# A change to a kernel

A Trainium2 kernel in Tile. Each change is traced through the code before it is run; then its result is given, and at the end why.

## The inputs

From the reference program:

~~~python
D_MODEL = 1024
BATCH = 1
SEQ = 512
DEPTH = 1
GRID_W = 64
CTX_LEN = 256
D_MIX = 2 * D_MODEL
SSD_WIDTH = D_MIX // 2
SSD_HEAD_DIM = 64
SSD_HEADS = SSD_WIDTH // SSD_HEAD_DIM
SSD_GROUPS = 2
SSD_HPG = SSD_HEADS // SSD_GROUPS
SSD_STATE = 128
SSD_CONV_CH = SSD_WIDTH + 2 * SSD_GROUPS * SSD_STATE
GDN_WIDTH = D_MIX - SSD_WIDTH
GDN_HEAD_DIM = 128
GDN_HEADS = GDN_WIDTH // GDN_HEAD_DIM
GDN_CONV_CH = 3 * GDN_WIDTH
N_DIR = 2
CONV_K = 5
CHUNK = 64
D_IN_PROJ = SSD_WIDTH + SSD_CONV_CH + N_DIR * SSD_HEADS + GDN_CONV_CH + GDN_WIDTH + 2 * N_DIR * GDN_HEADS
D_FF = ((8 * D_MODEL // 3 + 255) // 256) * 256
DEEPNORM_ALPHA = (2.0 * DEPTH) ** 0.25
DEEPNORM_BETA = (8.0 * DEPTH) ** -0.25
DT_MIN = 1e-3
DT_MAX = 1e-1
LN_EPS = 1e-5
RMS_EPS = 1e-6
kernel_name = "hymba_ssd_gdn_deepnorm_prefix_dit"
f32 = jnp.float32
_drawn_inputs = setup_inputs
def setup_inputs(seed: int = 0) -> dict:
    key = jax.random.key(seed)
    ks = iter(jax.random.split(key, 32))
    def nrm(shape, scale):
        return jax.random.normal(next(ks), shape, f32) * scale
    def dt_bias(shape):
        u = jax.random.uniform(next(ks), shape, f32)
        dt = jnp.exp(u * (math.log(DT_MAX) - math.log(DT_MIN)) + math.log(DT_MIN))
        return dt + jnp.log(-jnp.expm1(-dt))
    def a_log(shape):
        return jnp.log(jax.random.uniform(next(ks), shape, f32, 1.0, 16.0))
    L = DEPTH
    return {
        "x": nrm((BATCH, SEQ, D_MODEL), 1.0),
        "c": nrm((BATCH, D_MODEL), 1.0),
        "ctx": nrm((BATCH, CTX_LEN, D_MODEL), 1.0),
        "c_ctx": nrm((D_MODEL,), 1.0),
        "w_ada": nrm((L, D_MODEL, 6 * D_MODEL), D_MODEL ** -0.5),
        "b_ada": nrm((L, 6 * D_MODEL), 0.02),
        "w_in": nrm((L, D_MODEL, D_IN_PROJ), D_MODEL ** -0.5),
        "conv_w_ssd": nrm((L, CONV_K, SSD_CONV_CH), CONV_K ** -0.5),
        "conv_b_ssd": nrm((L, SSD_CONV_CH), 0.02),
        "dt_bias_ssd": dt_bias((L, N_DIR, SSD_HEADS)),
        "a_log_ssd": a_log((L, N_DIR, SSD_HEADS)),
        "d_skip_ssd": 1.0 + nrm((L, SSD_HEADS), 0.1),
        "norm_w_ssd": 1.0 + nrm((L, SSD_WIDTH), 0.1),
        "conv_w_gdn": nrm((L, CONV_K, GDN_CONV_CH), CONV_K ** -0.5),
        "dt_bias_gdn": dt_bias((L, N_DIR, GDN_HEADS)),
        "a_log_gdn": a_log((L, N_DIR, GDN_HEADS)),
        "norm_w_gdn": 1.0 + nrm((L, GDN_HEAD_DIM), 0.1),
        "w_out": nrm((L, D_MIX, D_MODEL), D_MIX ** -0.5 * DEEPNORM_BETA),
        "ln1_g": 1.0 + nrm((L, D_MODEL), 0.1),
        "ln1_b": nrm((L, D_MODEL), 0.02),
        "w_ffn_gate": nrm((L, D_MODEL, D_FF), D_MODEL ** -0.5),
        "w_ffn_up": nrm((L, D_MODEL, D_FF), D_MODEL ** -0.5),
        "w_ffn_down": nrm((L, D_FF, D_MODEL), D_FF ** -0.5 * DEEPNORM_BETA),
        "ln2_g": 1.0 + nrm((L, D_MODEL), 0.1),
        "ln2_b": nrm((L, D_MODEL), 0.02),
    }
def setup_inputs(seed=0):
    import zlib
    import numpy as np
    out = dict(_drawn_inputs(seed))
    spreads = {}
    factors = {'ctx': 3.531,
     'c_ctx': 2.747,
     'b_ada': 2.777,
     'conv_b_ssd': 8.0,
     'd_skip_ssd': 7.254,
     'norm_w_ssd': 2.721,
     'a_log_gdn': 12.173,
     'norm_w_gdn': 3.036,
     'ln1_b': 2.758,
     'ln2_b': 2.858}
    for name, (base, spread) in spreads.items():
        noise = np.random.default_rng([zlib.crc32(name.encode()), seed]).standard_normal(out[name].shape)
        drawn = base * np.exp(spread * noise) if base else spread * noise
        out[name] = __import__('jax').numpy.asarray(drawn.astype(out[name].dtype))
    for name, factor in factors.items():
        out[name] = (out[name] * factor).astype(out[name].dtype)
    return out
~~~

## The kernel

This version passes the check below. Parts that the changes do not touch are left out, as marked.

~~~python
import math
from contextlib import ExitStack
from itertools import chain
import concourse.bass as bass
import concourse.tile as tile
from concourse import mybir
from concourse._compat import with_exitstack
F32 = mybir.dt.float32
F32R = mybir.dt.float32r
AF = mybir.ActivationFunctionType
ALU = mybir.AluOpType
AX = mybir.AxisListType
D = 1024
SEQ = 512
CTX = 256
TOK = SEQ + CTX
KD = D // 128
DFF = 2816
KF = DFF // 128
# ... lines 20 to 33 left out
    ln1_g, ln1_b, w_ffn_gate, w_ffn_up, w_ffn_down, ln2_g, ln2_b, out, dump=None, stop=99,
):
    nc = tc.nc
    V, S, G, T = nc.vector, nc.scalar, nc.gpsimd, nc.tensor
    if dump is None:
        def dump(name, ap):
            pass
    const = ctx.enter_context(tc.tile_pool(name="const", bufs=1))
    wp = ctx.enter_context(tc.tile_pool(name="wp", bufs=2))
    dram = ctx.enter_context(tc.tile_pool(name="dram", bufs=1, space=bass.MemoryType.DRAM))
    mmps = ctx.enter_context(ExitStack())
    psm = mmps.enter_context(tc.tile_pool(name="psm", bufs=3, space=bass.MemoryType.PSUM))
    psa = mmps.enter_context(tc.tile_pool(name="psa", bufs=1, space=bass.MemoryType.PSUM))
    pst_ = mmps.enter_context(tc.tile_pool(name="pst_", bufs=1, space=bass.MemoryType.PSUM))
    psc = mmps.enter_context(tc.tile_pool(name="psc", bufs=1, space=bass.MemoryType.PSUM))
    def pa(shape, name):
        return psa.tile(shape, F32, tag="pa", name=name)
    def ptp(shape, name):
        return pst_.tile(shape, F32, tag="tp", name=name)
    def pch(shape, name, tag):
        return psc.tile(shape, F32, tag=tag, name=name)
    ident = const.tile([128, 128], F32, name="ident")
    G.memset(ident, 0.0)
    G.affine_select(out=ident, in_=ident, compare_op=ALU.not_equal, fill=1.0, base=0,
                    pattern=[[-1, 128]], channel_multiplier=1)
# ... lines 59 to 61 left out
        G.affine_select(out=t, in_=t, compare_op=ALU.is_ge, fill=fill, base=0,
                        pattern=[[1 if upper else -1, n]], channel_multiplier=-1 if upper else 1)
# ... lines 64 to 70 left out
    V.tensor_copy(out=grd64[0:64, 0, :], in_=grd_f[0:64, 0:64])
    V.tensor_copy(out=grd64[64:128, 0, :], in_=grd_b[64:128, 64:128])
    V.tensor_copy(out=grd64[0:64, 1, :], in_=grd_b[0:64, 0:64])
    V.tensor_copy(out=grd64[64:128, 1, :], in_=grd_f[64:128, 64:128])
    V.tensor_copy(out=grdA[0:64, :], in_=grd_f[0:64, 0:64])
    V.tensor_copy(out=grdA[64:128, :], in_=grd_f[64:128, 64:128])
    below = const.tile([128, 128], mybir.dt.uint8, name="below")
    V.tensor_scalar(out=below, in0=grd_f, scalar1=0.0, scalar2=None, op0=ALU.is_lt)
    mhalf = const.tile([128, 64], F32, name="mhalf")
    G.memset(mhalf, -0.5)
    mixer = ctx.enter_context(ExitStack())
    hstack = ctx.enter_context(ExitStack())
# ... lines 83 to 90 left out
    nw_ssd = vecs[:, 120:128]
    cw_gdn = vecs[:, 128:248].rearrange("p (s m) -> p s m", s=5)
    nw_gdn = vecs[:, 248:249]
    ln1c = vecs[:, 256:272].rearrange("p (a m) -> p a m", a=2)
    with tc.tile_pool(name="setup", bufs=1) as sp:
# ... lines 96 to 104 left out
        for t in range(6):
            src = x[0, t * 128:(t + 1) * 128, :] if t < 4 else ctxt[0, (t - 4) * 128:(t - 3) * 128, :]
# ... lines 107 to 120 left out
        V.tensor_copy(out=vecs[:, 0:249], in_=pv[:, 0:249])
        V.tensor_copy(out=vecs[:, 256:272], in_=pv[:, 256:272])
        xT = sp.tile([128, KD, TOK], F32, name="xT")
        for k in range(KD):
            pt = psm.tile([128, 512], F32, tag="mm", name="pt")
            pt2 = psm.tile([128, 256], F32, tag="mm", name="pt2")
            for t in range(6):
                dst = pt[:, t * 128:(t + 1) * 128] if t < 4 else pt2[:, (t - 4) * 128:(t - 3) * 128]
# ... lines 129 to 133 left out
        S.activation(out=s16, in_=c16, func=AF.Silu)
        pc = pa([128, 16], "pc")
        T.transpose(pc, s16, ident[0:16, 0:16])
        V.tensor_copy(out=sil, in_=pc)
        silc = const.tile([128, 8], F32, name="silc")
        V.tensor_copy(out=silc, in_=sil[:, 0:8])
# ... lines 140 to 151 left out
        V.tensor_tensor(out=mod.rearrange("p (g m) i -> p g m i", g=4),
                        in0=pmod.rearrange("p m (g r) -> p g m r", g=4)[:, :, :, 0:2],
                        in1=bada[:, 0:16].rearrange("p (g m) -> p g m", g=4).unsqueeze(3).to_broadcast([128, 4, 4, 2]),
                        op=ALU.add)
        V.tensor_scalar(out=mod[:, 8:16, :], in0=mod[:, 8:16, :], scalar1=1.0, scalar2=None, op0=ALU.add)
# ... lines 157 to 165 left out
    def load(src, kt=KD, n=128):
        w = wp.tile([128, kt, n], F32, tag="raw", bufs=3, name="raw")
        nc.sync.dma_start(out=w, in_=src)
        return w
    def split(raw, lo_eng):
        kt = raw.shape[1]
        n = raw.shape[2]
        hi = wp.tile([128, kt, n], F32R, tag="hi", bufs=2, name="hi")
        lo = wp.tile([128, kt, n], F32R, tag="lo", bufs=2, name="lo")
        S.copy(out=hi, in_=raw)
        lo_eng.tensor_tensor(out=lo, in0=raw, in1=hi.bitcast(F32), op=ALU.subtract)
        return hi, lo
    def mm3(ps, hi, lo, a_hi, a_lo, kt, first=True, last=True):
# ... lines 179 to 184 left out
    h_lat = ([hhi[:, k, 0:SEQ] for k in range(KD)], [hlo[:, k, 0:SEQ] for k in range(KD)])
    h_ctx = ([hhi[:, k, SEQ:TOK] for k in range(KD)], [hlo[:, k, SEQ:TOK] for k in range(KD)])
    def proj(raw, with_ctx, lo_eng=G):
        hi, lo = split(raw, lo_eng)
        pl = psm.tile([128, SEQ], F32, tag="mm", name="pl")
        mm3(pl, hi, lo, *h_lat, KD)
        pcx = None
        if with_ctx:
            pcx = psm.tile([128, CTX], F32, tag="mm", name="pcx")
# ... lines 194 to 201 stand in the diff
        s = src[:, 0:SEQ].rearrange("p (c t) -> p c t", t=64)
        op(d[:, 0:8:2, :], s[:, 0:4, :])
        for cc in range(4, 8):
            op(d[:, 2 * (7 - cc) + 1, :], s[:, cc, :])
        if with_ctx:
            d = dst[:, SEQ:TOK].rearrange("p (c t) -> p c t", t=64)
            s = src[:, SEQ:TOK].rearrange("p (c t) -> p c t", t=64)
# ... lines 209 to 228 left out
        S.activation(out=out, in_=in_, func=AF.Silu)
    def to_tok(srcT, nt, evac):
        for t0 in range(0, nt, 4):
            n = min(4, nt - t0)
            pt = ptp([128, n, 128], "ptok")
# ... lines 234 to 268 stand in the diff
        xtok, btok, bT, cT = r["xtok"], r["btok"], r["bT"], r["cT"]
# ... lines 270 to 283 stand in the diff
        V.tensor_tensor(out=cf, in0=cf, in1=bcv[:, 96 + 8 * g:104 + 8 * g].unsqueeze(1).to_broadcast([128, 4, 8]), op=ALU.add)
        yacc = r["yacc"] = sd.tile([128, 4, 512], F32, tag="yacc", name="yacc")
        for t in range(4):
            G.tensor_tensor(out=yacc[:, t, :].rearrange("p (h c) -> p h c", h=8), in0=x4[:, t], in1=b3(cf[:, t, :], 64), op=ALU.mult)
        cur = [None, None]
        orders = ([4, 5, 0, 1, 2, 3], [5, 4, 3, 2, 1, 0])
        for i in range(6):
# ... lines 291 to 297 stand in the diff
                                    in1=b3(eacs[:, d, t, hs], 64), op=ALU.mult)
                    G.tensor_tensor(out=yacc[:, t, :], in0=yacc[:, t, :], in1=yo, op=ALU.add)
                if i == 5:
                    continue
# ... lines 302 to 308 stand in the diff
                    S.copy(out=new, in_=pst)
                else:
                    V.tensor_tensor(out=new.rearrange("p (h c) -> p h c", h=8),
                                    in0=cur[d].rearrange("p (h c) -> p h c", h=8),
                                    in1=b3(decs[:, d, t, hs], 64), op=ALU.mult)
                    V.tensor_tensor(out=new, in0=new, in1=pst, op=ALU.add)
                cur[d] = new
            yield
    def ssd_intra(g, r):
        cbt, yacc = r["cbt"], r["yacc"]
        x4 = r["xtok"].rearrange("p t (h c) -> p t h c", h=8)
        hs = slice(8 * g, 8 * g + 8)
        msk = below.unsqueeze(1).to_broadcast([128, 8, 128])
        for t in range(4):
            rows_ = []
            for d in range(2):
                rb = sd.tile([128, 8, 128], F32, tag=f"rb{d}", bufs=2, name="rb")
                nc.sync.dma_start(out=rb.rearrange("p h l -> p (h l)"),
                                  in_=a_d[d, t, hs, :].rearrange("h l -> (h l)").unsqueeze(0).to_broadcast([128, 1024]))
                rows_.append(rb)
            rf, rb = rows_
            for j in range(8):
                S.activation(out=rf[:, j, :], in_=rf[:, j, :], func=AF.Identity, bias=nacs[:, t, 8 * g + j:8 * g + j + 1])
            G.tensor_tensor(out=rb, in0=rb, in1=b3(acs[:, 1, t, hs], 128), op=ALU.subtract)
            V.copy_predicated(rf, msk, rb)
            S.activation(out=rf, in_=rf, func=AF.Exp)
            V.tensor_tensor(out=rf, in0=rf, in1=cbt[:, t, :].unsqueeze(1).to_broadcast([128, 8, 128]), op=ALU.mult)
            G.tensor_tensor(out=rb, in0=rf, in1=b3(dtc[:, t, 16 + 8 * g:24 + 8 * g], 128), op=ALU.mult)
# ... lines 337 to 349 stand in the diff
            S.activation(out=zt[:, t, :], in_=yacc[:, t, :], func=AF.Square, accum_out=ss[:, t:t + 1])
        V.tensor_scalar(out=ss, in0=ss, scalar1=1.0 / 512, scalar2=RMS_EPS, op0=ALU.mult, op1=ALU.add)
        G.tensor_tensor(out=ss, in0=ss, in1=mhalf[:, 0:4], op=ALU.pow)
# ... lines 353 to 365 stand in the diff
    def perm_silu(acc, dlat, dctx):
        a = acc[:, 0:SEQ].rearrange("p (c t) -> p c t", t=64)
        silu(dlat[:, :, 0, :], a[:, 0:4, :])
        for cc in range(4, 8):
            silu(dlat[:, 7 - cc, 1, :], a[:, cc, :])
        if dctx is not None:
            a = acc[:, SEQ:TOK].rearrange("p (c t) -> p c t", t=64)
# ... lines 373 to 387 left out
    def gdn_proj(hg):
        for i in range(2):
            h = 2 * hg + i
            for nm, m in (("k", 8 + h), ("v", 16 + h), ("q", h)):
                pl, pcx = proj(load(win(QKV0 + 128 * m, 128)), nm != "q")
                acc = conv(pl, pcx, cw_gdn[:, :, m], None)
                src = cv.tile([128, 6, 128], F32, tag="chT", name="src")
                perm_silu(acc, halves(src[:, 0:4, :]), None if nm == "q" else halves(src[:, 4:6, :]))
                if nm == "q":
                    nc.scalar.dma_start(out=qT_d[h], in_=src[:, 0:4, :])
                    def ev(pt):
                        for j in range(4):
                            jk = cv.tile([128, 128], F32, tag="junk", bufs=1, name="jk")
                            S.activation(out=jk, in_=pt[:, j, :], func=AF.Square, accum_out=ssq[:, h, j:j + 1])
                    pairs_to_tok(src, 4, ev)
                else:
                    dst = cv.tile([128, 6, 128], F32, tag="dst", name="dst")
                    pairs_to_tok(src[:, 0:4, :], 4, lambda pt: S.copy(out=dst[:, 0:4, :], in_=pt))
                    pairs_to_tok(src[:, 4:6, :], 2, lambda pt: S.copy(out=dst[:, 4:6, :], in_=pt))
                    if nm == "k":
                        nc.scalar.dma_start(out=kT_d[h], in_=src)
                        for j in range(6):
                            jk = cv.tile([128, 128], F32, tag="junk", bufs=1, name="jk")
                            S.activation(out=jk, in_=dst[:, j, :], func=AF.Square, accum_out=ssk[:, h, j:j + 1])
                    nc.scalar.dma_start(out=(kt_d if nm == "k" else vt_d)[h], in_=dst)
                yield
    def gdn_load(hg):
        r = {"k": gp.tile([128, 2, 6, 128], F32, tag="kl", bufs=2, name="kl"),
             "q": gp.tile([128, 2, 4, 128], F32, tag="ql", bufs=2, name="ql")}
        nc.sync.dma_start(out=r["k"], in_=kT_d[2 * hg:2 * hg + 2].rearrange("h p j t -> p h j t"))
        nc.sync.dma_start(out=r["q"], in_=qT_d[2 * hg:2 * hg + 2].rearrange("h p j t -> p h j t"))
        return r
    def gdn_prep(hg, r):
# ... lines 421 to 424 left out
        V.tensor_scalar(out=sk, in0=sk, scalar1=RMS_EPS, scalar2=None, op0=ALU.add)
        G.tensor_tensor(out=r2, in0=sk, in1=mhalf[:, 0:12].rearrange("p (a b) -> p a b", a=2), op=ALU.pow)
        rb2 = r2.unsqueeze(2).to_broadcast([128, 2, 2, 6])
        beta = lb[:, 1, hs]
        c1 = gd.tile([128, 2, 2, 6], F32, tag="c1", bufs=2, name="c1")
# ... lines 430 to 432 left out
        V.tensor_tensor(out=c1, in0=rb2, in1=beta, op=ALU.mult)
        V.tensor_tensor(out=ee, in0=c1, in1=rb2, op=ALU.mult)
# ... lines 435 to 442 left out
        S.copy(out=er, in_=pe)
# ... lines 444 to 446 left out
        at = gd.tile([128, 32, 64], F32, tag="at", name="at")
# ... lines 448 to 452 left out
        V.tensor_tensor(out=a24, in0=a24, in1=b3(gsc[:, n0:n0 + 24], 64), op=ALU.subtract)
        V.tensor_tensor(out=a24, in0=a24, in1=grdA.unsqueeze(1).to_broadcast([128, 24, 64]), op=ALU.min)
# ... lines 455 to 464 left out
        S.activation(out=a24, in_=a24, func=AF.Exp)
        S.activation(out=qk, in_=qk, func=AF.Exp)
# ... lines 467 to 500 left out
        V.transpose(out=us.rearrange("p a b -> p b a"), in_=at[:, :, 0:32].rearrange("p n b -> p b n"))
# ... lines 502 to 512 left out
        V.transpose(out=rx.rearrange("p n b -> p b n"), in_=rr.rearrange("p a b -> p b a"))
        V.transpose(out=ry.rearrange("p n a -> p a n"), in_=rr)
# ... lines 515 to 517 left out
        for b0 in (0, 12):
            py = pa([128, 12, 32], "py1")
# ... lines 520 to 535 left out
            for ty in range(2):
                a, b = b0 + 6 * ty, b0 + 6 * ty + 6
                for hf in range(2):
                    s0, s1 = slice(64 * hf, 64 * hf + 32), slice(64 * hf + 32, 64 * hf + 64)
                    src = rx if ty == hf else ry
# ... lines 541 to 546 left out
        V.tensor_tensor(out=tt, in0=tt, in1=b3(c1.rearrange(fl), 64), op=ALU.mult)
        r["tt"] = tt.rearrange("p (h y j) t -> p h y j t", h=2, y=2)
        return r
    def gdn_chain(hg, r):
        n0 = 24 * hg
        hs = slice(2 * hg, 2 * hg + 2)
        oacc = gd.tile([128, 4, 2, 128], F32, tag="oacc", name="oacc")
# ... lines 554 to 556 left out
        lo, up = slice(0, 64), slice(64, 128)
        for si, (ty, j) in enumerate(STEPS):
# ... lines 559 to 590 left out
            for i in range(2):
                if not last:
                    if i == 0:
                        pDs = psc.tile([128, 2, 2, 128], F32, tag="pD", name="pD")
                    pD = pDs[:, i]
# ... lines 596 to 614 left out
            if lat and ty == Q_:
                G.tensor_tensor(out=oacc[:, j], in0=oacc[:, j], in1=oq, op=ALU.add)
        return oacc
    def gate_proj(h):
        pl, _ = proj(load(win(GATE0 + 128 * h, 128)), False)
        gT = cv.tile([128, 4, 128], F32, tag="chT", name="gT")
        perm_silu(pl, halves(gT), None)
        pt = ptp([128, 4, 128], "pgt")
        for j in range(4):
            T.transpose(pt[:, j, :], gT[:, j, :], ident)
# ... lines 625 to 631 stand in the diff
            for j in range(4):
                S.activation(out=jk, in_=oacc[:, j, i, :], func=AF.Square, accum_out=f[:, i, j:j + 1])
        fs = gd.tile([128, 2, 4], F32, tag="fs", name="fs")
        hs = slice(2 * hg, 2 * hg + 2)
        V.tensor_scalar(out=fs, in0=ssq[:, hs, :], scalar1=RMS_EPS, scalar2=128.0 * RMS_EPS, op0=ALU.add, op1=ALU.mult)
        V.scalar_tensor_tensor(out=f, in0=f, scalar=1.0 / 128, in1=fs, op0=ALU.mult, op1=ALU.add)
        G.tensor_tensor(out=f, in0=f, in1=mhalf[:, 0:8].rearrange("p (a b) -> p a b", a=2), op=ALU.pow)
        for i in range(2):
# ... lines 640 to 656 stand in the diff
            dump(f"yT{8 + h}", yT)
    def run(*gens):
        for g_ in gens:
            for _ in g_:
                pass
    def weave(*parts):
        live = [[0.5 / n, n, g_] for g_, n in parts]
        while live:
            e = min(live, key=lambda x_: x_[0])
            try:
                next(e[2])
# ... lines 668 to 675 stand in the diff
    cum_b = tri("cum_b", 1.0, 0.0, 128, False, sm)
    cumP = sm.tile([128, 128], F32, name="cumP")
    cumQ = sm.tile([128, 128], F32, name="cumQ")
    one_l = sm.tile([128, 128], F32, name="one_l")
    one_u = sm.tile([128, 128], F32, name="one_u")
    for t_ in (cumP, cumQ, one_l, one_u):
        G.memset(t_, 0.0)
    G.memset(one_l[0:64, :], 1.0)
    G.memset(one_u[64:128, :], 1.0)
    V.tensor_copy(out=cumP[0:64, 0:64], in_=cum_f[0:64, 0:64])
    V.tensor_copy(out=cumP[64:128, 64:128], in_=cum_b[64:128, 64:128])
    V.tensor_copy(out=cumQ[0:64, 0:64], in_=cum_b[0:64, 0:64])
    V.tensor_copy(out=cumQ[64:128, 64:128], in_=cum_f[64:128, 64:128])
    raws = wp.tile([128, KD, 128], F32, tag="raw", bufs=3, name="raws")
# ... lines 690 to 693 left out
    R = cv.tile([128, TOK], F32, tag="chT", name="R")[0:64]
    S.copy(out=R[:, 0:SEQ], in_=ps_l[0:64, :])
    V.tensor_copy(out=R[:, SEQ:TOK], in_=ps_c[0:64, :])
# ... lines 697 to 706 left out
    S.activation(out=aex, in_=bcv[:, 48:96], func=AF.Exp)
    V.tensor_scalar(out=aex, in0=aex, scalar1=-1.0, scalar2=None, op0=ALU.mult)
    Rp = cv.tile([128, TOK], F32, tag="chT", name="Rp")[0:64]
# ... lines 710 to 715 left out
    NS = 48
    xs_ = sm.tile([128, 6, NS], F32, tag="xs_", name="xs_")
    V.tensor_tensor(out=xs_[:, :, 0:32], in0=pn[:, :, 0:32],
                    in1=bcv[:, 0:32].unsqueeze(1).to_broadcast([128, 6, 32]), op=ALU.add)
    V.tensor_tensor(out=xs_[:, :, 32:48], in0=pp[:, :, 48:64],
                    in1=bcv[:, 32:48].unsqueeze(1).to_broadcast([128, 6, 16]), op=ALU.add)
# ... lines 722 to 725 left out
    V.tensor_scalar(out=e_, in0=xs_, scalar1=-1.0, scalar2=None, op0=ALU.mult)
    V.tensor_tensor(out=e_, in0=e_, in1=xs_, op=ALU.min)
    S.activation(out=e_, in_=e_, func=AF.Exp)
    V.tensor_scalar(out=z_, in0=e_, scalar1=2.0, scalar2=None, op0=ALU.add)
    V.reciprocal(out=z_, in_=z_)
    V.tensor_tensor(out=z_, in0=z_, in1=e_, op=ALU.mult)
    V.tensor_tensor(out=q_, in0=z_, in1=z_, op=ALU.mult)
    V.tensor_scalar(out=p_, in0=q_, scalar1=1.0 / 17.0, scalar2=None, op0=ALU.mult)
    for n in (15, 13, 11, 9, 7, 5, 3):
# ... lines 735 to 741 stand in the diff
    gl = sm.tile([128, 6, 2, 16], F32, tag="gl", name="gl")
    V.tensor_tensor(out=gl[:, :, 0, :], in0=spl[:, :, 32:48],
                    in1=aex[:, 32:48].unsqueeze(1).to_broadcast([128, 6, 16]), op=ALU.mult)
    S.activation(out=gl[:, :, 1, :], in_=pp[:, :, 32:48], func=AF.Exp, scale=-1.0)
    V.tensor_scalar(out=gl[:, :, 1, :], in0=gl[:, :, 1, :], scalar1=1.0, scalar2=None, op0=ALU.add)
    V.reciprocal(out=gl[:, :, 1, :], in_=gl[:, :, 1, :])
    lb = const.tile([128, 2, 8, 2, 6], F32, name="lb")
# ... lines 749 to 764 left out
    V.tensor_copy(out=gcol, in_=pg[:, 0, :])
    S.activation(out=decl, in_=pg[:, 1:3, :], func=AF.Exp)
    V.tensor_tensor(out=wend[0:64], in0=pg[0:64, 1, :], in1=gcol[0:64], op=ALU.subtract)
    V.tensor_tensor(out=wend[64:128], in0=pg[64:128, 2, :], in1=gcol[64:128], op=ALU.subtract)
# ... lines 769 to 793 left out
                    op=ALU.mult)
    pacs = pa([128, 2, 192], "pacs")
# ... lines 796 to 808 stand in the diff
    V.tensor_tensor(out=wdt.rearrange(f2), in0=pacs[:, 1, :], in1=acs.rearrange(f2), op=ALU.subtract)
    V.tensor_scalar(out=wdt, in0=wdt, scalar1=0.0, scalar2=None, op0=ALU.min)
    S.activation(out=wdt.rearrange(f2), in_=wdt.rearrange(f2), func=AF.Exp)
    V.tensor_tensor(out=wdt.rearrange("p d t h -> p t d h"), in0=wdt.rearrange("p d t h -> p t d h"),
                    in1=dtc.rearrange("p t (d h) -> p t d h", d=2), op=ALU.mult)
    dump("acs", acs)
    a_d = dram.tile([2, 4, 16, 128], F32, name="a_d")
    for d in range(2):
        par = pa([64, 128], "par")
        T.transpose(par, acs[:, d, 0:4, :].rearrange("p t h -> p (t h)"), ident)
        arw = sm.tile([64, 128], F32, tag="arw", bufs=2, name="arw")
# ... lines 820 to 873 stand in the diff
            w = pool.tile([128, D], F32, tag="wa2", bufs=2, name="wa2")
            nc.sync.dma_start(out=w, in_=w_ada[0, k * 128:(k + 1) * 128, seg * D:(seg + 1) * D])
            if k == 0:
                V.tensor_scalar(out=acc, in0=w, scalar1=silc[:, 0:1], scalar2=None, op0=ALU.mult)
            else:
                V.scalar_tensor_tensor(out=acc, in0=w, scalar=silc[:, k:k + 1], in1=acc, op0=ALU.mult, op1=ALU.add)
        if isinstance(row, int):
            pb = pst([128, 8], "pb8")
            for m in range(8):
                T.matmul(pb[:, m:m + 1], acc[:, m * 128:(m + 1) * 128], ones[:, 0:1], start=True, stop=True)
            V.tensor_tensor(out=mod2[:, row], in0=pb, in1=bada[:, 8 * seg:8 * seg + 8], op=ALU.add)
        else:
            for n in range(2):
# ... lines 887 to 894 stand in the diff
        hi = pool.tile([128, 2, 512], F32R, tag="hi", bufs=nb, name="whi")
        lo = pool.tile([128, 2, 512], F32R, tag="lo", bufs=nb, name="wlo")
        V.tensor_tensor(out=raw, in0=raw, in1=gate[:, n0:n0 + 512].unsqueeze(1).to_broadcast([128, 2, 512]), op=ALU.mult)
        split_to(raw, hi, lo, G)
        return hi, lo
    def split_to(raw, hi, lo, eng):
        S.copy(out=hi, in_=raw)
        eng.tensor_tensor(out=lo, in0=raw, in1=hi.bitcast(F32), op=ALU.subtract)
    def load_act(pool, kk):
        raw = wp.tile([128, SEQ], F32, tag="raw", bufs=3, name="yraw")
        nc.sync.dma_start(out=raw, in_=yT_d[kk])
        hi = pool.tile([128, SEQ], F32R, tag="yhi", bufs=2, name="yhi")
        lo = pool.tile([128, SEQ], F32R, tag="ylo", bufs=2, name="ylo")
        split_to(raw, hi, lo, G)
        return hi, lo
    def mmt(ps, ahi, alo, whi, wlo, first, last):
        T.matmul(ps, ahi, whi, start=first, stop=False)
        T.matmul(ps, ahi, wlo, start=False, stop=False)
        T.matmul(ps, alo, whi, start=False, stop=last)
    def tok(t):
        return slice(t * 128, (t + 1) * 128)
    def add_x1(ps, t, n):
        xs = x1[:, t, n * 512:(n + 1) * 512]
# ... lines 918 to 924 stand in the diff
                    yhi, ylo = load_act(fp, kk + q)
                    for t in range(4):
                        mmt(pss[t], yhi[:, tok(t)], ylo[:, tok(t)], whi[:, q], wlo[:, q], kk + q == k0, kk + q == k1 - 1)
            for t in range(4):
                add_x1(pss[t], t, n)
    def stats(t, n, st):
        V.bn_stats(out=st[:, n, :], in_=x1[:, t, n * 512:(n + 1) * 512])
    def rstd(st):
        mv = post.tile([128, 2], F32, tag="bmv", bufs=2, name="bmv")
        V.bn_aggr(out=mv, in_=st.rearrange("p a b -> p (a b)"))
        rs = post.tile([128, 1], F32, tag="brs", bufs=2, name="brs")
        V.tensor_scalar(out=rs, in0=mv[:, 1:2], scalar1=LN_EPS, scalar2=None, op0=ALU.add)
        G.tensor_tensor(out=rs, in0=rs, in1=mhalf[:, 0:1], op=ALU.pow)
        return mv[:, 0:1], rs
    def stat_tile():
# ... lines 940 to 980 stand in the diff
        stats(t, 0, st[t])
    for t in range(4):
        pw = psm.tile([128, 512], F32, tag="mm", name="pw")
        for kk in range(4):
            whi, wlo = wres[kk // 2]
            mmt(pw, om[kk][0][:, tok(t)], om[kk][1][:, tok(t)], whi[:, kk % 2], wlo[:, kk % 2], kk == 0, kk == 3)
        add_x1(pw, t, 1)
# ... lines 988 to 992 left out
        for k4 in range(2):
# ... lines 994 to 998 left out
            for q in range(4):
                k = 4 * k4 + q
                V.tensor_scalar(out=hb[:, q, :], in0=ph[:, q, :], scalar1=mod2[:, 0, k:k + 1], scalar2=mod2[:, 1, k:k + 1],
                                op0=ALU.mult, op1=ALU.add)
            S.copy(out=h2hi[:, 4 * k4:4 * k4 + 4, tok(t)], in_=hb)
            G.tensor_tensor(out=h2lo[:, 4 * k4:4 * k4 + 4, tok(t)], in0=hb, in1=h2hi[:, 4 * k4:4 * k4 + 4, tok(t)].bitcast(F32),
                            op=ALU.subtract)
    f2s.close()
# ... lines 1007 to 1014 stand in the diff
        return split(load(wsrc[0].rearrange("(k p) c -> p k c", p=128)[:, :, m * 128:(m + 1) * 128]), G)
    def ffn_mm(ps, hl, a, b):
        mm3(ps[:, a:b], *hl, [h2hi[:, k, a:b] for k in range(KD)], [h2lo[:, k, a:b] for k in range(KD)], KD)
    for m in range(KF):
        pgu = [psm.tile([128, SEQ], F32, tag="mm", name="pf") for _ in range(2)]
# ... lines 1020 to 1023 left out
        sg = fq.tile([128, SEQ], F32, tag="sg", bufs=2, name="sg")
        silu(sg, pgu[0])
        V.tensor_tensor(out=sg, in0=sg, in1=pgu[1], op=ALU.mult)
        S.copy(out=guhi[:, m, :], in_=sg)
        V.tensor_tensor(out=gulo[:, m, :], in0=sg, in1=guhi[:, m, :].bitcast(F32), op=ALU.subtract)
# ... lines 1029 to 1035 stand in the diff
            for t in range(4):
                V.tensor_tensor(out=x1[:, t, :], in0=x1[:, t, :], in1=lnr[0], op=ALU.mult)
                V.tensor_tensor(out=x1[:, t, :], in0=x1[:, t, :], in1=lnr[1], op=ALU.add)
# ... lines 1039 to 1045 stand in the diff
        held = []
        for kk in range(0, KF, 2):
            keep = n == 1 and kk >= KF - RES
            whi, wlo = slab(w_ffn_down[0], kk, n * 512, g2, rp if keep else wp, RES // 2 if keep else 2)
            if keep:
                held.append((kk, whi, wlo))
                continue
# ... lines 1053 to 1071 left out
def kernel(**inputs):
# ... lines 1073 to 1079 left out
    for name in _INS:
        a = _np.ascontiguousarray(inputs[name])
        arrays[f"in_{name}_dram"] = a
        args.append(nc.dram_tensor(f"in_{name}_dram", a.shape, _mybir.dt.from_np(a.dtype), kind="ExternalInput").ap())
    for i, (shape, dtype) in enumerate(_OUTS):
        dt = _mybir.dt.from_np(_np.dtype(dtype))
        args.append(nc.dram_tensor(f"out_{i}_dram", shape, dt, kind="ExternalOutput").ap())
# ... lines 1087 to 1090 left out
~~~

## The check

Each version is built for the chip and then run in the instruction-level simulator with its race detector on. The run must end, and the outputs must be finite and agree with the reference within bounds. A version can fail by a data race, a semaphore race, a deadlock, NaN or inf, wrong values, a read of memory that it has not written, or a refusal by the build. The simulator fills memory that was never written with NaN and refuses most reads of bytes that still belong to an earlier tile. Tile gives a tile its slot at its first write; tiles of one tag take their slots in the order in which the code first writes them, while other ready work may be reordered; a deadlock over slots is found when the kernel is built.

## Change 1, to the kernel above

~~~diff
--- before.py
+++ after.py
@@ -194,8 +194,8 @@
             mm3(pcx, hi, lo, *h_ctx, KD)
         return pl, pcx
     cv = hstack.enter_context(tc.tile_pool(name="cv", bufs=2, side="right"))
-    ssd_stack = ctx.enter_context(ExitStack())
-    sd = ssd_stack.enter_context(tc.tile_pool(name="sd", bufs=1))
+    gd = mixer.enter_context(tc.tile_pool(name="gd", bufs=1))
+    gp = mixer.enter_context(tc.tile_pool(name="gp", bufs=1))
     yT_d = dram.tile([16, 128, SEQ], F32, name="yT_d")
     def permuted(op, dst, src, with_ctx, dctx=None, sctx=None):
         d = dst[:, 0:SEQ].rearrange("p (c t) -> p c t", t=64)
@@ -234,35 +234,49 @@
             for t in range(n):
                 T.transpose(pt[:, t, :], srcT[:, (t0 + t) * 128:(t0 + t + 1) * 128], ident)
             evac(t0, n, pt)
-    def ssd_proj(g, r):
-        xtok = r["xtok"] = sd.tile([128, 6, 512], F32, tag="xtok", name="xtok")
-        bT = r["bT"] = sd.tile([128, TOK], F32, tag="bT", name="bT")
-        cT = r["cT"] = sd.tile([128, SEQ], F32, tag="cT", name="cT")
-        btok = r["btok"] = sd.tile([128, 6, 128], F32, tag="btok", name="btok")
+    bT_d = dram.tile([2, 128, TOK], F32, name="bT_d")
+    cT_d = dram.tile([2, 128, SEQ], F32, name="cT_d")
+    bt_d = dram.tile([2, 128, 6, 128], F32, name="bt_d")
+    xt_d = dram.tile([2, 128, 6, 512], F32, name="xt_d")
+    zt_d = dram.tile([2, 128, 4, 512], F32, name="zt_d")
+    def spill_tok(srcT, nt, dst_d):
+        dst = cv.tile([128, 6, 128], F32, tag="dst", name="dst")
+        to_tok(srcT, nt, lambda t0, n, p: S.copy(out=dst[:, t0:t0 + n, :], in_=p))
+        nc.scalar.dma_start(out=dst_d, in_=dst[:, 0:nt, :])
+    def ssd_proj(g):
         pl, pcx = proj(load(win(XBC0 + 1024 + 128 * g, 128)), True)
         m = 8 + g
+        bT = cv.tile([128, TOK], F32, tag="chT", name="bT")
         silu(bT, conv(pl, pcx, cw_ssd[:, :, m], cb_ssd[:, m:m + 1]))
-        to_tok(bT, 6, lambda t0, n, p: S.copy(out=btok[:, t0:t0 + n, :], in_=p))
+        nc.scalar.dma_start(out=bT_d[g], in_=bT)
+        spill_tok(bT, 6, bt_d[g])
         yield
         pl, pcx = proj(load(win(XBC0 + 1280 + 128 * g, 128)), False)
         m = 10 + g
+        cT = cv.tile([128, TOK], F32, tag="chT", name="cT")[:, 0:SEQ]
         silu(cT, conv(pl, None, cw_ssd[:, :, m], cb_ssd[:, m:m + 1])[:, 0:SEQ])
+        nc.scalar.dma_start(out=cT_d[g], in_=cT)
         yield
         for i in range(4):
             m = 4 * g + i
             pl, pcx = proj(load(win(XBC0 + 128 * m, 128)), True)
             xsT = cv.tile([128, TOK], F32, tag="chT", name="xsT")
             silu(xsT, conv(pl, pcx, cw_ssd[:, :, m], cb_ssd[:, m:m + 1]))
-            to_tok(xsT, 6, lambda t0, n, p: S.copy(out=xtok[:, t0:t0 + n, i * 128:(i + 1) * 128], in_=p))
+            spill_tok(xsT, 6, xt_d[g, :, :, i * 128:(i + 1) * 128])
             yield
-    def z_proj(g, r):
-        zt = r["zt"] = sd.tile([128, 4, 512], F32, tag="zt", name="zt")
+    def z_proj(g):
         for i in range(4):
             pl, _ = proj(load(win(Z0 + 512 * g + 128 * i, 128)), False)
-            zT = cv.tile([128, SEQ], F32, tag="chT", name="zT")
+            zT = cv.tile([128, TOK], F32, tag="chT", name="zT")[:, 0:SEQ]
             silu(zT, pl)
-            to_tok(zT, 4, lambda t0, n, p: S.copy(out=zt[:, :, i * 128:(i + 1) * 128], in_=p))
+            spill_tok(zT, 4, zt_d[g, :, :, i * 128:(i + 1) * 128])
             yield
+    def ssd_load(g, pool):
+        r = {"xtok": pool.tile([128, 6, 512], F32, name="xtok"), "bT": pool.tile([128, TOK], F32, name="bT"),
+             "cT": pool.tile([128, SEQ], F32, name="cT"), "btok": pool.tile([128, 6, 128], F32, name="btok")}
+        for nm, src in (("btok", bt_d), ("xtok", xt_d), ("bT", bT_d), ("cT", cT_d)):
+            nc.sync.dma_start(out=r[nm], in_=src[g])
+        return r
     def b3(ap, n):
         return ap.unsqueeze(2).to_broadcast([ap.shape[0], ap.shape[1], n])
     def ssd_states(g, r):
@@ -270,14 +284,14 @@
         hs = slice(8 * g, 8 * g + 8)
         x4 = xtok.rearrange("p t (h c) -> p t h c", h=8)
         cbt = r["cbt"] = sd.tile([128, 4, 128], F32, tag="cbt", name="cbt")
-        pcb = pa([128, 4, 128], "pcb")
+        pcb = ptp([128, 4, 128], "pcb")
         for t in range(4):
             T.matmul(pcb[:, t, :], bT[:, t * 128:(t + 1) * 128], cT[:, t * 128:(t + 1) * 128], start=True, stop=True)
         S.copy(out=cbt, in_=pcb)
         cbd = sd.tile([128, 4], F32, tag="cbd", name="cbd")
         cf = sd.tile([128, 4, 8], F32, tag="cf", name="cf")
         for t in range(4):
-            jk = cv.tile([128, 128], F32, tag="junk", bufs=1, name="jk")
+            jk = sd.tile([128, 128], F32, tag="jk", name="jk")
             V.tensor_tensor(out=jk, in0=cbt[:, t, :], in1=ident, op=ALU.mult)
             S.activation(out=jk, in_=jk, func=AF.Copy, accum_out=cbd[:, t:t + 1])
         V.tensor_tensor(out=cf, in0=dtc[:, 0:4, 16 + 8 * g:24 + 8 * g], in1=b3(cbd, 8), op=ALU.mult)
@@ -291,7 +305,7 @@
             for d in range(2):
                 t = orders[d][i]
                 if t < 4:
-                    po = pch([128, 512], "po", "c0")
+                    po = ptp([128, 512], "po")
                     T.matmul(po, cT[:, t * 128:(t + 1) * 128], cur[d], start=True, stop=True)
                     yo = sd.tile([128, 512], F32, tag="yo", bufs=2, name="yo")
                     V.tensor_tensor(out=yo.rearrange("p (h c) -> p h c", h=8), in0=po.rearrange("p (h c) -> p h c", h=8),
@@ -302,7 +316,7 @@
                 xw = sd.tile([128, 512], F32, tag="xw", bufs=2, name="xw")
                 V.tensor_tensor(out=xw.rearrange("p (h c) -> p h c", h=8), in0=x4[:, t],
                                 in1=b3(wdt[:, d, t, hs], 64), op=ALU.mult)
-                pst = pch([128, 512], "pst", "c1")
+                pst = psm.tile([128, 512], F32, tag="mm", name="pst")
                 T.matmul(pst, btok[:, t, :], xw, start=True, stop=True)
                 new = sd.tile([128, 512], F32, tag=f"st{d}", bufs=2, name="state")
                 if cur[d] is None:
@@ -337,13 +351,15 @@
             for j in range(8):
                 S.activation(out=rf[:, j, :], in_=rf[:, j, :], func=AF.Copy, scale=dtc[:, t, 8 * g + j:8 * g + j + 1])
             V.copy_predicated(rf, msk, rb)
-            pd = pch([128, 512], "pd", "pD")
+            pd = psm.tile([128, 512], F32, tag="mm", name="pd")
             for j in range(8):
                 T.matmul(pd[:, j * 64:(j + 1) * 64], rf[:, j, :], x4[:, t, j, :], start=True, stop=True)
             V.tensor_tensor(out=yacc[:, t, :], in0=yacc[:, t, :], in1=pd, op=ALU.add)
             yield
-    def ssd_finish(g, r):
-        yacc, zt = r["yacc"], r["zt"]
+    def ssd_finish(g, r, keep=None):
+        yacc = r["yacc"]
+        zt = sd.tile([128, 4, 512], F32, tag="zt", name="zt")
+        nc.sync.dma_start(out=zt, in_=zt_d[g])
         ss = sd.tile([128, 4], F32, tag="ss", name="ss")
         for t in range(4):
             G.tensor_tensor(out=yacc[:, t, :], in0=yacc[:, t, :], in1=zt[:, t, :], op=ALU.mult)
@@ -353,13 +369,19 @@
         for t in range(4):
             V.tensor_scalar(out=yacc[:, t, :], in0=yacc[:, t, :], scalar1=ss[:, t:t + 1], scalar2=None, op0=ALU.mult)
         for i in range(4):
-            py = pa([128, 4, 128], "py")
+            py = psm.tile([128, 4, 128], F32, tag="mm", name="py")
             for t in range(4):
                 T.transpose(py[:, t, :], yacc[:, t, i * 128:(i + 1) * 128], ident)
+            py = py.rearrange("p t c -> p (t c)")
+            w = nw_ssd[:, 4 * g + i:4 * g + i + 1]
+            if keep is not None:
+                S.activation(out=keep[:, i, 0], in_=py, func=AF.Copy, scale=w)
+                V.scalar_tensor_tensor(out=keep[:, i, 1], in0=py, scalar=w, in1=keep[:, i, 0].bitcast(F32),
+                                       op0=ALU.mult, op1=ALU.subtract)
+                continue
             yT = sd.tile([128, SEQ], F32, tag="yT", bufs=2, name="yT")
-            S.activation(out=yT, in_=py.rearrange("p t c -> p (t c)"), func=AF.Copy, scale=nw_ssd[:, 4 * g + i:4 * g + i + 1])
+            S.activation(out=yT, in_=py, func=AF.Copy, scale=w)
             nc.scalar.dma_start(out=yT_d[4 * g + i], in_=yT)
-            dump(f"yT{4 * g + i}", yT)
     o_d = dram.tile([4, 128, 4, 2, 128], F32, name="o_d")
     ssq = const.tile([128, 8, 4], F32, name="ssq")
     ssk = const.tile([128, 8, 6], F32, name="ssk")
@@ -625,7 +647,7 @@
         gt = cv.tile([128, 4, 128], F32, tag="dst", name="gt")
         S.copy(out=gt, in_=pt)
         nc.scalar.dma_start(out=gate_d[h], in_=gt)
-    def gdn_finish(hg, oacc, keep=None):
+    def gdn_finish(hg, oacc):
         f = gd.tile([128, 2, 4], F32, tag="f", name="f")
         jk = gd.tile([128, 128], F32, tag="fx", name="jk")
         for i in range(2):
@@ -640,17 +662,12 @@
             h = 2 * hg + i
             gt = gd.tile([128, 4, 128], F32, tag="fx", name="gt")
             nc.sync.dma_start(out=gt, in_=gate_d[h])
-            pT = pa([128, 8, 64], "poT")
+            pT = pch([128, 8, 64], "poT", "c0")
             for j in range(4):
                 V.scalar_tensor_tensor(out=oacc[:, j, i, :], in0=oacc[:, j, i, :], scalar=f[:, i, j:j + 1], in1=gt[:, j, :],
                                        op0=ALU.mult, op1=ALU.mult)
                 T.transpose(pT[:, j:8 - j:7 - 2 * j, :], oacc[:, j, i, :], ident)
             pT = pT.rearrange("p c t -> p (c t)")
-            if keep is not None:
-                S.activation(out=keep[:, i, 0], in_=pT, func=AF.Copy, scale=nw_gdn)
-                V.scalar_tensor_tensor(out=keep[:, i, 1], in0=pT, scalar=nw_gdn, in1=keep[:, i, 0].bitcast(F32),
-                                       op0=ALU.mult, op1=ALU.subtract)
-                continue
             yT = gd.tile([128, SEQ], F32, tag="fx", name="oT")
             S.activation(out=yT, in_=pT, func=AF.Copy, scale=nw_gdn)
             nc.scalar.dma_start(out=yT_d[8 + h], in_=yT)
@@ -668,8 +685,7 @@
                 e[0] += 1.0 / e[1]
             except StopIteration:
                 live.remove(e)
-    S0, S1 = {}, {}
-    run(ssd_proj(0, S0))
+    run(gdn_proj(0))
     smstack = ctx.enter_context(ExitStack())
     sm = smstack.enter_context(tc.tile_pool(name="sm", bufs=1))
     cum_f = tri("cum_f", 1.0, 0.0, 128, True, sm)
@@ -735,7 +751,7 @@
         V.scalar_tensor_tensor(out=p_, in0=p_, scalar=1.0 / n, in1=q_, op0=ALU.add, op1=ALU.mult)
     V.scalar_tensor_tensor(out=p_, in0=p_, scalar=1.0, in1=z_, op0=ALU.add, op1=ALU.mult)
     V.tensor_scalar(out=xs_, in0=xs_, scalar1=0.0, scalar2=None, op0=ALU.max)
-    spl = sd.tile([128, 6, NS], F32, name="spl")
+    spl = const.tile([128, 6, NS], F32, name="spl")
     V.scalar_tensor_tensor(out=spl, in0=p_, scalar=2.0, in1=xs_, op0=ALU.mult, op1=ALU.add)
     dump("spl", spl)
     dtc = spl[:, :, 0:32]
@@ -796,13 +812,13 @@
     T.matmul(pacs[:, 0, 0:96], cum_f, las[:, 0].rearrange("p t h -> p (t h)"), start=True, stop=True)
     T.matmul(pacs[:, 0, 96:192], cum_b, las[:, 1].rearrange("p t h -> p (t h)"), start=True, stop=True)
     T.matmul(pacs[:, 1, :], ones, las.rearrange("p d t h -> p (d t h)"), start=True, stop=True)
-    acs = sd.tile([128, 2, 6, 16], F32, name="acs")
-    eacs = sd.tile([128, 2, 6, 16], F32, name="eacs")
-    decs = sd.tile([128, 2, 6, 16], F32, name="decs")
-    wdt = sd.tile([128, 2, 6, 16], F32, name="wdt")
+    acs = const.tile([128, 2, 6, 16], F32, name="acs")
+    eacs = const.tile([128, 2, 6, 16], F32, name="eacs")
+    decs = const.tile([128, 2, 6, 16], F32, name="decs")
+    wdt = const.tile([128, 2, 6, 16], F32, name="wdt")
     f2 = "p d t h -> p (d t h)"
     V.tensor_copy(out=acs.rearrange(f2), in_=pacs[:, 0, :])
-    nacs = sd.tile([128, 6, 16], F32, name="nacs")
+    nacs = const.tile([128, 6, 16], F32, name="nacs")
     V.tensor_scalar(out=nacs, in0=acs[:, 0], scalar1=-1.0, scalar2=None, op0=ALU.mult)
     S.activation(out=eacs.rearrange(f2), in_=pacs[:, 0, :], func=AF.Exp)
     S.activation(out=decs.rearrange(f2), in_=pacs[:, 1, :], func=AF.Exp)
@@ -820,54 +836,33 @@
         V.tensor_copy(out=arw, in_=par)
         nc.sync.dma_start(out=a_d[d].rearrange("t h l -> (t h) l"), in_=arw)
     smstack.close()
-    weave((chain(z_proj(0, S0), gdn_proj(0)), 10), (chain(ssd_states(0, S0), ssd_intra(0, S0)), 10))
-    ssd_finish(0, S0)
-    run(ssd_proj(1, S1))
-    weave((chain(z_proj(1, S1), gdn_proj(1)), 10), (chain(ssd_states(1, S1), ssd_intra(1, S1)), 10))
-    ssd_finish(1, S1)
-    ssd_stack.close()
-    if stop <= 2:
-        return
-    gd = mixer.enter_context(tc.tile_pool(name="gd", bufs=1))
-    gp = mixer.enter_context(tc.tile_pool(name="gp", bufs=1))
     kdz = [gd.tile([128, 2, 2, 128], F32, name=f"kdz{i}") for i in range(3)]
     for t_ in kdz:
         G.memset(t_, 0.0)
-    R0, R1 = gdn_load(0), gdn_load(1)
-    gdn_prep(0, R0)
-    oa = gdn_chain(0, R0)
-    gdn_prep(1, R1)
-    run(gdn_proj(2), gdn_proj(3))
-    for h in range(4):
-        gate_proj(h)
-    R2 = gdn_load(2)
-    gdn_finish(0, oa)
-    oa = gdn_chain(1, R1)
-    gdn_prep(2, R2)
-    for h in range(4, 8):
-        gate_proj(h)
-    gdn_finish(1, oa)
-    R3 = gdn_load(3)
-    oa = gdn_chain(2, R2)
-    gdn_prep(3, R3)
-    gdn_finish(2, oa)
-    hstack.close()
-    post = ctx.enter_context(tc.tile_pool(name="post", bufs=1, side="right"))
-    x1 = post.tile([128, 4, D], F32, name="x1")
-    for t in range(4):
-        nc.sync.dma_start(out=x1[:, t, :], in_=x[0, t * 128:(t + 1) * 128, :])
-    mod2 = post.tile([128, 2, 8], F32, name="mod2")
-    f1 = ctx.enter_context(ExitStack())
-    fp = f1.enter_context(tc.tile_pool(name="fp", bufs=1, side="right"))
-    ohl = fp.tile([128, 2, 2, SEQ], F32R, name="ohl")
-    oa = gdn_chain(3, R3)
-    gdn_finish(3, oa, ohl)
-    if stop <= 3:
-        return
+    def gates(a, b):
+        for h in range(a, b):
+            gate_proj(h)
+            yield
+    R = gdn_load(0)
+    gdn_prep(0, R)
+    run(gdn_proj(1))
+    fills = [chain(gdn_proj(2), gates(0, 2), ssd_proj(0)), chain(gdn_proj(3), gates(2, 4), ssd_proj(1)),
+             chain(gates(4, 6), z_proj(0)), chain(gates(6, 8), z_proj(1))]
+    for hg in range(4):
+        oa = gdn_chain(hg, R)
+        if hg < 3:
+            R = gdn_load(hg + 1)
+            gdn_prep(hg + 1, R)
+        run(fills[hg])
+        if hg == 3:
+            hstack.close()
+        gdn_finish(hg, oa)
     def bc_row(pool, nm, src):
         t = pool.tile([128, D], F32, tag=nm, name=nm)
         nc.sync.dma_start(out=t, in_=src.to_broadcast([128, D]))
         return t
+    def pch1(shape, name):
+        return pch(shape, name, "c1")
     def ada_segment(pool, seg, row, pst):
         acc = pool.tile([128, D], F32, tag="aacc", name="aacc")
         for k in range(KD):
@@ -887,8 +882,27 @@
                 pb = pst([128, 512], "pb")
                 T.matmul(pb, ones, acc[:, n * 512:(n + 1) * 512], start=True, stop=True)
                 V.tensor_tensor(out=row[:, n * 512:(n + 1) * 512], in0=row[:, n * 512:(n + 1) * 512], in1=pb, op=ALU.add)
+    ssd_stack = ctx.enter_context(ExitStack())
+    sd = ssd_stack.enter_context(tc.tile_pool(name="sd", bufs=1, side="right"))
+    S0 = ssd_load(0, sd)
+    run(ssd_states(0, S0), ssd_intra(0, S0))
+    ssd_finish(0, S0)
+    mixer.close()
+    post = ctx.enter_context(tc.tile_pool(name="post", bufs=1))
+    x1 = post.tile([128, 4, D], F32, name="x1")
+    for t in range(4):
+        nc.sync.dma_start(out=x1[:, t, :], in_=x[0, t * 128:(t + 1) * 128, :])
+    mod2 = post.tile([128, 2, 8], F32, name="mod2")
+    f1 = ctx.enter_context(ExitStack())
+    fp = f1.enter_context(tc.tile_pool(name="fp", bufs=1))
+    yhl = fp.tile([128, 4, 2, SEQ], F32R, name="yhl")
+    S1 = ssd_load(1, fp)
+    run(ssd_states(1, S1), ssd_intra(1, S1))
+    ssd_finish(1, S1, yhl)
+    if stop <= 3:
+        return
     g1 = bc_row(fp, "g1", b_ada[:, 2 * D:3 * D])
-    ada_segment(fp, 2, g1, ptp)
+    ada_segment(fp, 2, g1, pch1)
     def slab(w2d, k0, n0, gate, pool, nb):
         raw = wp.tile([128, 2, 512], F32, tag="raw", bufs=3, name="raw")
         nc.sync.dma_start(out=raw, in_=w2d[k0 * 128:(k0 + 2) * 128, n0:n0 + 512].rearrange("(k p) c -> p k c", p=128))
@@ -918,7 +932,7 @@
         V.tensor_tensor(out=xs, in0=xs, in1=ps, op=ALU.add)
     def out_part(k0, k1):
         for n in range(2):
-            pss = [psm.tile([128, 512], F32, tag="mm", name="pw") for _ in range(3)] + [ptp([128, 512], "pw")]
+            pss = [pch([128, 512], "pw", g_) for g_ in ("c0", "c1", "pD")] + [pa([128, 512], "pw")]
             for kk in range(k0, k1, 2):
                 whi, wlo = slab(w_out[0], kk, n * 512, g1, wp, 2)
                 for q in range(2):
@@ -940,41 +954,33 @@
         return post.tile([128, 2, 6], F32, tag="bst", bufs=4, name="bst")
     for t in range(4):
         V.tensor_scalar(out=x1[:, t, :], in0=x1[:, t, :], scalar1=ALPHA, scalar2=None, op0=ALU.mult)
-    out_part(0, 8)
-    ada_segment(fp, 3, 1, ptp)
-    ada_segment(fp, 4, 0, ptp)
+    out_part(8, 16)
+    ada_segment(fp, 3, 1, pch1)
+    ada_segment(fp, 4, 0, pch1)
     V.tensor_scalar(out=mod2[:, 0], in0=mod2[:, 0], scalar1=1.0, scalar2=None, op0=ALU.add)
     tmc = post.tile([128, 8], F32, name="tmc")
     V.tensor_tensor(out=tmc, in0=ln1c[:, 1], in1=mod2[:, 0], op=ALU.mult)
     V.tensor_tensor(out=mod2[:, 1], in0=mod2[:, 1], in1=tmc, op=ALU.add)
     V.tensor_tensor(out=mod2[:, 0], in0=mod2[:, 0], in1=ln1c[:, 0], op=ALU.mult)
-    out_part(8, 12)
-    mixer.close()
+    out_part(0, 4)
+    ssd_stack.close()
     mmps.close()
     psm = ctx.enter_context(tc.tile_pool(name="psm2", bufs=5, space=bass.MemoryType.PSUM))
     psa = ctx.enter_context(tc.tile_pool(name="psa2", bufs=3, space=bass.MemoryType.PSUM))
     h2s = ctx.enter_context(ExitStack())
-    h2p = h2s.enter_context(tc.tile_pool(name="h2p", bufs=1))
+    h2p = h2s.enter_context(tc.tile_pool(name="h2p", bufs=1, side="right"))
     h2hi = h2p.tile([128, KD, SEQ], F32R, name="h2hi")
     h2lo = h2p.tile([128, KD, SEQ], F32R, name="h2lo")
     f2s = ctx.enter_context(ExitStack())
-    fq2 = f2s.enter_context(tc.tile_pool(name="fp2", bufs=1))
-    om = []
-    for kk in (12, 13):
-        hi = fq2.tile([128, SEQ], F32R, tag=f"ohi{kk}", name="ohi")
-        lo = fq2.tile([128, SEQ], F32R, tag=f"olo{kk}", name="olo")
-        raw = wp.tile([128, SEQ], F32, tag="raw", bufs=3, name="yraw")
-        nc.sync.dma_start(out=raw, in_=yT_d[kk])
-        split_to(raw, hi, lo, G)
-        om.append((hi, lo))
-    om += [(ohl[:, i, 0], ohl[:, i, 1]) for i in range(2)]
+    fq2 = f2s.enter_context(tc.tile_pool(name="fp2", bufs=1, side="right"))
+    om = [(yhl[:, i, 0], yhl[:, i, 1]) for i in range(4)]
     pss = [psm.tile([128, 512], F32, tag="mm", name="pw") for _ in range(4)]
     for kk in range(0, 4, 2):
-        whi, wlo = slab(w_out[0], 12 + kk, 0, g1, wp, 2)
+        whi, wlo = slab(w_out[0], 4 + kk, 0, g1, wp, 2)
         for q in range(2):
             for t in range(4):
                 mmt(pss[t], om[kk + q][0][:, tok(t)], om[kk + q][1][:, tok(t)], whi[:, q], wlo[:, q], kk + q == 0, kk + q == 3)
-    wres = [slab(w_out[0], 12 + kk, 512, g1, fq2, 2) for kk in range(0, 4, 2)]
+    wres = [slab(w_out[0], 4 + kk, 512, g1, fq2, 2) for kk in range(0, 4, 2)]
     st = [stat_tile() for _ in range(4)]
     for t in range(4):
         add_x1(pss[t], t, 0)
@@ -1007,8 +1013,8 @@
     f1.close()
     def paf(shape, name):
         return psa.tile(shape, F32, tag="pa", name=name)
-    dn = ctx.enter_context(tc.tile_pool(name="dn", bufs=1, side="right"))
-    fq = ctx.enter_context(tc.tile_pool(name="fq", bufs=1, side="right"))
+    dn = ctx.enter_context(tc.tile_pool(name="dn", bufs=1))
+    fq = ctx.enter_context(tc.tile_pool(name="fq", bufs=1))
     guhi = fq.tile([128, KF, SEQ], F32R, name="guhi")
     gulo = fq.tile([128, KF, SEQ], F32R, name="gulo")
     def ffn_slab(wsrc, m):
@@ -1029,7 +1035,7 @@
         if m == 2:
             g2 = bc_row(dn, "g2", b_ada[:, 5 * D:6 * D])
             lnr = [bc_row(dn, "ln0", ln1_g), bc_row(dn, "ln1", ln1_b)]
-            with tc.tile_pool(name="ad5", bufs=1, side="right") as ad5:
+            with tc.tile_pool(name="ad5", bufs=1) as ad5:
                 ada_segment(ad5, 5, g2, paf)
             for r_ in lnr:
                 V.tensor_scalar(out=r_, in0=r_, scalar1=ALPHA, scalar2=None, op0=ALU.mult)
@@ -1039,7 +1045,7 @@
             lnr = [bc_row(dn, "ln0", ln2_g), bc_row(dn, "ln1", ln2_b)]
     h2s.close()
     RES = 8
-    rp = ctx.enter_context(tc.tile_pool(name="rp", bufs=1))
+    rp = ctx.enter_context(tc.tile_pool(name="rp", bufs=1, side="right"))
     st = [stat_tile() for _ in range(4)]
     for n in range(2):
         pss = [psm.tile([128, 512], F32, tag="mm", name="pd2") for _ in range(4)]
~~~

### Trace

1. The diff, in order.
   - Pools: `sd` goes from early left to late right. `gd` and `gp` open early on the left, in `mixer`.
   - `ssd_proj` and `z_proj` spill to new DRAM tiles `bT_d`, `cT_d`, `bt_d`, `xt_d`, `zt_d` through `cv` tags `chT` and `dst`. `ssd_load` reads four of them back.
   - `ssd_states` and `ssd_intra`: `pcb` and `po` move to tag `tp`, `pst` and `pd` to `mm`, `jk` to `sd`.
   - `ssd_finish` loads `zt`, puts `py` in `mm`, and gains `keep`. `gdn_finish` loses `keep`, and `poT` takes `c0`.
   - `spl`, `acs`, `eacs`, `decs`, `wdt`, `nacs` move to `const`.
   - The main order becomes GDN first, with fills, then SSD group 0, `mixer.close()`, `post`/`fp` on the left, SSD group 1.
   - `out_part` uses banks `c0`, `c1`, `pD`, `pa`. `ada_segment` uses `c1`. The ranges become 8..16, 0..4, and 4..7 from `yhl`.
   - `h2p`, `fp2`, `rp` go right; `dn`, `fq`, `ad5` go left.

2. Pool nesting. Left: `const`, `wp`, `gd`, `gp`, then `sm`, closed by `smstack.close()` before `kdz`. `mixer.close()` pops `gp` and `gd` with nothing printed above them; `post` and `fp` open after. Right: the `hstack` pools close at `hg == 3`, then `sd` opens and `ssd_stack.close()` pops it before `h2p` and `fp2`. `f2s.close()` pops `fp2`, `f1.close()` pops `fp` on the left, then `dn`, `fq` and the scoped `ad5` open there. `h2s.close()` empties the right side before `rp`. Each printed close takes the top of its side.

3. Does anything read a closed pool? Group 1 of SSD runs after `mixer.close()`. It reads `dtc`, `acs`, `nacs`, `eacs`, `decs`, `wdt`, all now `const`; `below`, `mhalf` and the r dict from `fp`; `yacc` and `cbt` from `sd`. `bcv` and `vecs` are allocated in lines left out. `bcv` was read after `smstack.close()` in the old code, so it is likely not in `sm`; the printed lines enter only `gd` and `gp` into `mixer`. The last `cv` users are in `fills[3]`, before `hstack.close()`; `gdn_finish(3)` uses `gd` and `psc`. `jk` in `ssd_states` had been a `cv` tile, which would now be closed, and the diff moves it to `sd`. No printed use is stale.

4. GDN order. Before the loop, projections 0 and 1 are done.
   - hg=0: chain 0, then `gdn_load(1)` reads `kT_d[2:4]`, written by `gdn_proj(1)`. The fill runs `gdn_proj(2)` and gates 0,1. `gdn_finish(0)` reads `gate_d[0..1]`: written.
   - hg=1: `gdn_load(2)` reads heads 4,5 from `fills[0]`; the fill writes heads 6,7 and gates 2,3.
   - hg=2: `gdn_load(3)` reads heads 6,7; gates 4,5 come from the fill.
   - hg=3: no load; gates 6,7 and `z_proj(1)`; finish 3.
   `kl` has two slots and at most two groups are live. `oacc` has one slot: finish hg precedes chain hg+1 in code, as its reuse needs. No cycle arises.

5. Is `c0` free for `poT`? It is [128,8,64] fp32, 2048 bytes, one bank. It is first written after chain hg's `c0` tiles and released by the activation to `yT` before chain hg+1's first `c0` tile. The PSUM pools total 3+1+1+3 = 8 banks, and no new tag is added.

6. Spill shapes. `spill_tok(bT, 6, ...)`: `to_tok` trips t0=0 (n=4) and t0=4 (n=2) fill all six columns of `dst`, and the DMA moves [128,6,128] into `bt_d[g]`. For `xt_d` the strip is i*128..(i+1)*128 with i=0..3, covering 512. For `zt_d`, nt=4 and only `dst[:, 0:4, :]` is written and read. `cT` is 512 columns of a 768-column tile, and only those are written and sent. Nothing unwritten travels.

7. Are the spills ordered with the reload? The DMA skill page warns that two DMAs on one queue are not ordered. `nc.scalar.dma_start(out=dst_d...)` and `nc.sync.dma_start(out=r[nm], in_=src[g])` both name tiles of the `dram` pool, so Tile tracks the dependency and waits on the completion semaphore. `zt_d` is read in `ssd_finish` the same way. Closed by those tile operands.

8. `ssd_load` gives no tag, only names. `kdz{i}` tiles are made likewise in a list in a one-slot pool and all three stay live, so the names separate them. `S0` sits in `sd`, `S1` in `fp`, and each is loaded once.

9. Generators: `run(ssd_states(...), ssd_intra(...))` exhausts the first before the second begins, so `r["cbt"]` and `r["yacc"]` exist. In states, `po` in `tp` (one slot) is read by `V` before the next `po`. `pst` rotates through three `mm` slots. `yacc`, `cbt`, `zt` (one slot) are reused for g=1 after finish(0) has read them.

10. `keep` path. `py` is PSUM [128,512]; `keep[:, i, 0]` is float32r in SBUF. The `V.scalar_tensor_tensor` takes one PSUM tensor, one SBUF tensor and a per-partition scalar `w`; the PSUM skill page allows one PSUM tensor input. Engine and operand spaces are legal.

11. Output projection. `out_part(8, 16)` reads `yT_d[8..15]`; `gdn_finish` without `keep` writes all of 8+h, h=0..7. `out_part(0, 4)` reads `yT_d[0..3]` from `ssd_finish(0)`. `yhl[:, i]` holds rows 4+i, matched by `slab(w_out[0], 4 + kk, ...)` at both n=0 and n=512. Rows 0..15 are each used once. `ALPHA` scales `x1` before the first part.

12. PSUM in `out_part`: four interleaved groups use four separate banks `c0`, `c1`, `pD`, `pa`, so one group's start flag cannot clear another's bits. For n=1 each bank waits on `add_x1`. `ada_segment` takes `c1` only between parts, and its `pb` tiles are read by `V` before reuse. `mmps.close()` follows the last `pch`.

13. Space in the SSD phase, per partition. `sd`: 20480 (S0) + 2048 + 144 + 512 + 8192 + 4096 + 4096 + 8192 + 16384 + 8192 + 16 + 4096 = 76448. `fp`: yhl 16384, S1 20480, g1 4096, aacc 4096, wa2 8192, yhi/ylo 8192 = 61440. `wp` 28672, `x1` 16384. Sum 182944 for group 1, after `mixer.close()`, leaving about 29,900 of about 212,800 for `const` and small tiles.

14. Is the FFN phase tighter, now that `const` grows by 1152 + 4*768 + 384 = 4608? guhi/gulo 90112, dn rows 12288, h2p 32768, ad5 12288, sg 8192/2 x 2 tiles.
    Correction to the last term: sg is 2048 x 2 = 4096. With `wp` 28672 and `x1` 16384 the sum is 196608, leaving 16384. The printed `const` tiles come to a few KiB, and the moved ones add 4608. Part of `const` is in lines left out, so an exact total cannot be formed; no overflow is shown.

15. GDN phase: `gd`, `gp` and `sm` now coexist with the `h` tiles and `cv`, where `sd` and `sm` did before. `gp` is 20480; much of `gd` is unprinted. The old `sd` held about 81 KB, so the exchange is plausible but not summable.

16. Weighing. No fault was established. The riskiest new access is the reload of `xt_d` and its siblings from DRAM, closed by Tile's tracking of the DRAM tiles in `nc.sync.dma_start(out=r[nm], in_=src[g])`. The remaining doubt is SBUF space in the GDN and FFN phases, a build refusal if it occurs. The forecast is a pass.

Verdict before the run: it passes the check (chance of passing: 77 in 100).

### Result

The version passed the check.

## Why change 1 passed

A near version deadlocked:

~~~text
DeadlockException: Deadlock detected!
Tile yacc_8029 (needed by I-8030, InstTensorTensor from kernel.py::301) is waiting for a slot of tag 'yacc' (without tag= or offset=, a tile's tag is its name) of pool 'sd' (bufs=1); all of that tag's slots are held by yacc_7726.
Tile yo_8086 (needed by I-8087, InstTensorTensor from kernel.py::311) is waiting for a slot of tag 'yo' (without tag= or offset=, a tile's tag is its name) of pool 'sd' (bufs=2); all of that tag's slots are held by yo_8062, yo_8074.
Tile po_8096 (needed by I-8097, InstMatmult from kernel.py::309) is waiting for a slot of tag 'tp' of pool 'pst_' (bufs=1); all of that tag's slots are held by po_8084.
[cut]
~~~

From that version to this one:

~~~diff
--- before.py
+++ after.py
@@ -887,4 +887,5 @@
     S0 = ssd_load(0, sd)
     run(ssd_states(0, S0), ssd_intra(0, S0))
+    ssd_finish(0, S0)
     mixer.close()
     post = ctx.enter_context(tc.tile_pool(name="post", bufs=1))
@@ -898,5 +899,4 @@
     S1 = ssd_load(1, fp)
     run(ssd_states(1, S1), ssd_intra(1, S1))
-    ssd_finish(0, S0)
     ssd_finish(1, S1, yhl)
     if stop <= 3:
~~~

The place that the near version breaks is `yacc`, which has one slot in `sd` (bufs=1). Group 1's first write of it needs group 0's tile released, and `ssd_finish(0, S0)` holds the last readers of that tile. The passing version calls it directly after `run(ssd_states(0, S0), ssd_intra(0, S0))`, before group 1's writes.

The near version calls it after `run(ssd_states(1, S1), ssd_intra(1, S1))`. The message then shows `yacc_8029` waiting on `yacc_7726`. The waits on `yo` and `po` follow: `yo` is read by `G.tensor_tensor(out=yacc[:, t, :], in0=yacc[:, t, :], in1=yo, op=ALU.add)`, which needs group 1's `yacc`, and `po` is read only to fill a `yo`.

Reordering does not rescue it, likely because of tag `mm`; the message is cut before any `mm` line. By the stated rule, tiles of one tag are first written in code order, so group 0's `py` comes behind group 1's `pst` and `pd`. Each `pd` is released by an add into group 1's `yacc`, which waits for group 0's finish. The deciding rule comes from the slot rule in the check and from the message. The deadlock is found at build, so nothing reaches a chip.

The trace in hindsight. The forecast was right. Step 9 decided it: "`yacc`, `cbt`, `zt` (one slot) are reused for g=1 after finish(0) has read them", which for `yacc` is the order the near version breaks. For `cbt` the step is false in its reason: `ssd_finish` does not read `cbt`, whose last reader is `ssd_intra`, so its reuse is safe without finish(0). The cycle through `mm` was not traced.

Step 12 is false in "`ada_segment` takes `c1` only between parts": `ada_segment(fp, 2, g1, pch1)` runs before either `out_part`. The closure stands, since nothing else holds `c1` there.

The byte sums 76448, 61440, 182944, 4608 and 196608 recount correctly. Steps 14 and 15 left space open because `const` and `gd` are partly unprinted; the pass settles that the build fits. Step 5 rested on `c0` uses in left-out lines of `gdn_chain`.

To carry over. When a stage that last reads a one-slot tile is moved past the next group's first write of that tag, check whether the moved stage also needs slots of another tag whose earlier tiles wait on that write.
